# A change to a kernel

A Trainium2 kernel in Tile. Each change is traced through the code before it is run; then its result is given, and at the end why.

## The inputs

From the reference program:

~~~python
D_MODEL = 1024
BATCH = 1
SEQ = 1024
DEPTH = 1
MIX_WIDTH = D_MODEL
SSM_WIDTH = MIX_WIDTH // 2
CONV_WIDTH = MIX_WIDTH - SSM_WIDTH
SSM_GROUP = 16
SSM_N_GROUPS = SSM_WIDTH // SSM_GROUP
SSM_STATE = 64
CONV_HEAD_DIM = 64
CONV_N_HEADS = CONV_WIDTH // CONV_HEAD_DIM
CONV_K = 3
DT_MIN = 0.001
DT_MAX = 0.1
EPS = 1e-6
IN_COLS = 2 * SSM_WIDTH + 4 * CONV_WIDTH
kernel_name = "hybrid_s5_shortconv_parallel_heads"
_drawn_inputs = setup_inputs
def setup_inputs(seed: int = 0) -> dict:
    key = jax.random.key(seed)
    ks = jax.random.split(key, 20)
    f32 = jnp.float32
    x = jax.random.normal(ks[0], (BATCH, SEQ, D_MODEL), f32)
    norm_gain = 1.0 + 0.02 * jax.random.normal(ks[1], (DEPTH, D_MODEL), f32)
    w_in = jax.random.normal(ks[2], (DEPTH, D_MODEL, IN_COLS), f32) * D_MODEL ** -0.5
    n = jnp.arange(SSM_STATE, dtype=f32)
    ssm_a_re = -0.5 + 0.01 * jax.random.normal(ks[3], (DEPTH, SSM_N_GROUPS, SSM_STATE), f32)
    ssm_a_im = math.pi * n + 0.01 * jax.random.normal(ks[4], (DEPTH, SSM_N_GROUPS, SSM_STATE), f32)
    ssm_log_dt = jax.random.uniform(ks[5], (DEPTH, SSM_N_GROUPS), f32,
                                    math.log(DT_MIN), math.log(DT_MAX))
    bscale = (2.0 * SSM_GROUP) ** -0.5
    ssm_b_re = jax.random.normal(ks[6], (DEPTH, SSM_N_GROUPS, SSM_STATE, SSM_GROUP), f32) * bscale
    ssm_b_im = jax.random.normal(ks[7], (DEPTH, SSM_N_GROUPS, SSM_STATE, SSM_GROUP), f32) * bscale
    cscale = (2.0 * SSM_STATE) ** -0.5
    ssm_c_re = jax.random.normal(ks[8], (DEPTH, SSM_N_GROUPS, SSM_GROUP, SSM_STATE), f32) * cscale
    ssm_c_im = jax.random.normal(ks[9], (DEPTH, SSM_N_GROUPS, SSM_GROUP, SSM_STATE), f32) * cscale
    ssm_d = 1.0 + 0.1 * jax.random.normal(ks[10], (DEPTH, SSM_N_GROUPS, SSM_GROUP), f32)
    w_glu = jax.random.normal(ks[11], (DEPTH, SSM_WIDTH, SSM_WIDTH), f32) * SSM_WIDTH ** -0.5
    b_glu = 0.01 * jax.random.normal(ks[12], (DEPTH, SSM_WIDTH), f32)
    conv_w = jax.random.normal(ks[13], (DEPTH, CONV_K, CONV_WIDTH), f32) * CONV_K ** -0.5
    w_out = jax.random.normal(ks[14], (DEPTH, MIX_WIDTH, D_MODEL), f32) * MIX_WIDTH ** -0.5
    final_norm_gain = 1.0 + 0.02 * jax.random.normal(ks[15], (D_MODEL,), f32)
    return {"x": x, "norm_gain": norm_gain, "w_in": w_in,
            "ssm_a_re": ssm_a_re, "ssm_a_im": ssm_a_im, "ssm_log_dt": ssm_log_dt,
            "ssm_b_re": ssm_b_re, "ssm_b_im": ssm_b_im,
            "ssm_c_re": ssm_c_re, "ssm_c_im": ssm_c_im, "ssm_d": ssm_d,
            "w_glu": w_glu, "b_glu": b_glu, "conv_w": conv_w, "w_out": w_out,
            "final_norm_gain": final_norm_gain}
def setup_inputs(seed=0):
    import zlib
    import numpy as np
    out = dict(_drawn_inputs(seed))
    spreads = {}
    factors = {'norm_gain': 3.255,
     'ssm_a_re': 64.0,
     'ssm_a_im': 47.432,
     'ssm_log_dt': 48.88,
     'ssm_b_re': 64.0,
     'ssm_b_im': 64.0,
     'ssm_c_re': 64.0,
     'ssm_c_im': 64.0,
     'ssm_d': 3.412,
     'b_glu': 200.0,
     'final_norm_gain': 23.222}
    for name, (base, spread) in spreads.items():
        noise = np.random.default_rng([zlib.crc32(name.encode()), seed]).standard_normal(out[name].shape)
        drawn = base * np.exp(spread * noise) if base else spread * noise
        out[name] = __import__('jax').numpy.asarray(drawn.astype(out[name].dtype))
    for name, factor in factors.items():
        out[name] = (out[name] * factor).astype(out[name].dtype)
    return out
~~~

## The kernel

This version passes the check below.

~~~python
import itertools
import math
from contextlib import ExitStack
import concourse.bass as bass
import concourse.tile as tile
from concourse import mybir
from concourse._compat import with_exitstack
from concourse.masks import make_identity
F32 = mybir.dt.float32
F32R = mybir.dt.float32r
I32 = mybir.dt.int32
AF = mybir.ActivationFunctionType
ALU = mybir.AluOpType
MUL, ADD, SUB = ALU.mult, ALU.add, ALU.subtract
PSUM = bass.MemoryType.PSUM
DRAM = bass.MemoryType.DRAM
P = 128
D = 1024
L = 1024
T = 8
C = L // T
KT = D // P
NB = 4
G = 8
NG = 32
H = 16
S = 64
EPS = 1e-6
WARM = 34
ORDER = ("p0 0 1 m0 q0 i0 2 p1 3 4 o0 5 m1 q1 i1 6 p2 7 8 o1 z0 m2 q2 i2 9 p3 z1 10 o2 z2 m3 q3 i3 11 z3 12 13 o3 14 z4 15 "
         "z6 z5 z7")
MAGIC = 12582912.0
LOG2E = 1.4426950408889634
def _bits(v, n):
    m, e = math.frexp(v)
    return math.ldexp(round(m * (1 << n)), e - n)
def _parts(v, n, count):
    out = []
    for _ in range(count - 1):
        p = _bits(v, n)
        out.append(p)
        v -= p
    out.append(v)
    return out
@with_exitstack
def hybrid_kernel(ctx: ExitStack, tc, x, norm_gain, w_in, a_re, a_im, log_dt, b_re, b_im,
                  c_re, c_im, d_skip, w_glu, b_glu, conv_w, w_out, final_gain, out):
    nc = tc.nc
    V, A, Q, PE = nc.vector, nc.scalar, nc.gpsimd, nc.tensor
    const = ctx.enter_context(tc.tile_pool(name="const", bufs=1))
    big = ctx.enter_context(tc.tile_pool(name="big", bufs=1))
    wst = ctx.enter_context(tc.tile_pool(name="wst", bufs=2))
    dram = ctx.enter_context(tc.tile_pool(name="dram", bufs=1, space=DRAM))
    pmm = ctx.enter_context(tc.tile_pool(name="pmm", bufs=4, space=PSUM))
    psm = ctx.enter_context(tc.tile_pool(name="psm", bufs=4, space=PSUM))
    x_ci = x[0].rearrange("(c i) d -> c i d", i=T)
    out_ci = out[0].rearrange("(c i) d -> c i d", i=T)
    w_in_k = w_in[0].rearrange("(k p) n -> p k n", p=P)
    ident = const.tile([P, P], F32, name="ident")
    make_identity(nc, ident)
    sgn = const.tile([P, 1], F32, name="sgn")
    V.memset(sgn[0:S], 1.0)
    V.memset(sgn[S:P], -1.0)
    nsgn = const.tile([P, 1], F32, name="nsgn")
    V.memset(nsgn[0:S], -1.0)
    V.memset(nsgn[S:P], 1.0)
    xh = [big.tile([P, KT, 512], F32R, tag=f"xh{k}", name=f"xh{k}") for k in range(2)]
    xl = [big.tile([P, KT, 512], F32R, tag=f"xl{k}", name=f"xl{k}") for k in range(2)]
    def rsqrt_steps(parts):
        vh, y, t = (const.tile([P, 1], F32, tag=f"rs_{q}", name=f"{q}_{rsqrt_steps.n}", bufs=4) for q in ("vh", "y", "t"))
        rsqrt_steps.n += 1
        ops = [lambda: V.tensor_scalar(vh, parts[0], 0.5 / D, 0.5 * EPS, MUL, ADD)]
        for part in parts[1:]:
            ops.append(lambda part=part: V.scalar_tensor_tensor(vh, part, 0.5 / D, vh, MUL, ADD))
        ops.append(lambda: V.tensor_scalar(y.bitcast(I32), vh.bitcast(I32), -0.5, 1593268703.0, MUL, ADD))
        for _ in range(3):
            ops.append(lambda: V.scalar_tensor_tensor(t, y, vh, y, MUL, MUL))
            ops.append(lambda: V.scalar_tensor_tensor(y, t, 1.5, y, SUB, MUL, reverse0=True))
        return ops, y
    rsqrt_steps.n = 0
    def split(hi, lo, src, eng=None):
        A.copy(hi, src)
        (eng or V).tensor_tensor(lo, src, hi.bitcast(F32), SUB)
    def load_raw(c0, nm):
        wr = wst.tile([P, KT, P], F32, tag="wr", name=f"wr{nm}", bufs=2)
        nc.sync.dma_start(wr, w_in_k[:, :, c0:c0 + P])
        return wr
    def split_w(wr, nm, perm=False):
        wh = wst.tile([P, KT, P], F32R, tag="wh", name=f"wh{nm}", bufs=3)
        wl = wst.tile([P, KT, P], F32R, tag="wl", name=f"wl{nm}", bufs=3)
        if perm:
            hv, lv = (w.rearrange("p k (h g) -> p k h g", g=G) for w in (wh, wl))
            split(hv, lv, wr.rearrange("p k (g h) -> p k h g", h=H))
        else:
            split(wh, wl, wr)
        return wh, wl
    def load_w(c0, nm, perm=False):
        with tc.high_priority():
            return split_w(load_raw(c0, nm), nm, perm)
    cvp = tc.alloc_tile_pool(name="cvp", bufs=1, side="right")
    pst = tc.alloc_tile_pool(name="pstage", bufs=1, side="right")
    xw = tc.alloc_tile_pool(name="xw", bufs=1, side="right")
    par = tc.alloc_tile_pool(name="par", bufs=1)
    xpool = tc.alloc_tile_pool(name="xstage", bufs=8)
    cb = big.tile([2 * NG, 3 * S * H], F32, tag="cy", name="cb")
    cb = cb.rearrange("g (r p h) -> g r p h", h=H, r=3)
    craw = pst.tile([NG, 2, H, S], F32, name="craw")
    lam_r = pst.tile([NG, 2, 2, S], F32, name="lam_r")
    ldt = pst.tile([P, NG], F32, name="ldt")
    d_r = pst.tile([NG, H], F32, name="d_r")
    rows = pst.tile([12, P], F32, name="rows")
    rowb = pst.tile([NB, P], F32, name="rowb")
    g1r = pst.tile([KT, P], F32, name="g1r")
    g1 = const.tile([P, KT], F32, name="g1")
    x_t = [xpool.tile([P, D], F32, tag="x", name=f"x{i}") for i in range(T)]
    def halves(i):
        return (slice(0, D // 2), slice(D // 2, D)) if i < 2 else (slice(0, D),)
    def load_x(i):
        for c in halves(i):
            nc.sync.dma_start(x_t[i][:, c], x_ci[:, i, c])
    raw = []
    load_x(0)
    nc.sync.dma_start(g1r, norm_gain[0].rearrange("(k p) -> k p", p=P))
    for i in (1, "w", "w", 2, 3, 4, "w", 5, 6, 7):
        if i == "w":
            raw.append(load_raw(len(raw) * P, f"u{len(raw)}"))
        else:
            load_x(i)
    for d in range(2):
        nc.sync.dma_start(lam_r[:, 0, d, :], a_re[0])
        nc.sync.dma_start(lam_r[:, 1, d, :], a_im[0])
    nc.sync.dma_start(ldt, log_dt[0].partition_broadcast(P))
    nc.sync.dma_start(d_r, d_skip[0])
    nc.sync.dma_start(rows, conv_w[0].rearrange("k (b p) -> (k b) p", p=P))
    nc.sync.dma_start(rowb, b_glu[0].rearrange("(b p) -> b p", p=P))
    rowp = pst.tile([NB, P], F32, name="rowp")
    Q.tensor_copy(rowp.rearrange("b (h g) -> b h g", g=G), rowb.rearrange("b (g h) -> b h g", h=H))
    nc.sync.dma_start(craw[:, 0], c_re[0])
    nc.sync.dma_start(craw[:, 1], c_im[0])
    for k, src in enumerate((b_re, b_im, b_re)):
        nc.sync.dma_start(cb[NG:2 * NG, k], src[0])
        A.copy(cb[0:NG, k], craw[:, k % 2].rearrange("g h p -> g p h"))
    pw = pmm.tile([P, P], F32, tag="mm", name="ps_warm")
    for n in range(WARM):
        PE.transpose(pw, ident, ident)
    ps = pmm.tile([P, KT], F32, tag="mm", name="ps_g1")
    PE.transpose(ps, g1r, ident[0:KT, 0:KT])
    V.tensor_copy(g1, ps)
    sums = {}
    def square(i):
        ss = const.tile([P, 2], F32, tag="ss", name=f"ss{i}", bufs=4)
        sq = big.tile([P, D], F32, tag="ys2", name=f"sq{i}")
        sums[i] = []
        for k, c in enumerate(halves(i)):
            A.activation(sq[:, c], x_t[i][:, c], AF.Square, accum_out=ss[:, k:k + 1])
            sums[i].append(ss[:, k:k + 1])
    def norm(*tiles):
        todo = [rsqrt_steps(sums[i]) for i in tiles]
        for ops in itertools.zip_longest(*[ops for ops, _ in todo]):
            for op in filter(None, ops):
                op()
        for i, (_, r) in zip(tiles, todo):
            if i == 0:
                A.activation(x_t[i], x_t[i], AF.Copy, scale=r)
            else:
                cut = D // 2 if i in (1, 2) else D
                for c in range(0, D, cut):
                    V.tensor_scalar_mul(x_t[i][:, c:c + cut], x_t[i][:, c:c + cut], r)
    def turn(pair):
        pss = [psm.tile([P, 2, 2, P], F32, tag="sm", name=f"ps_x{pair}{q}") for q in range(4)]
        for j in range(2):
            for kt in range(KT):
                PE.transpose(pss[kt // 2][:, kt % 2, j], x_t[2 * pair + j][:, kt * P:(kt + 1) * P], ident)
        return pss
    def gain(pair, pss):
        n = slice(pair % 2 * 256, pair % 2 * 256 + 256)
        for kt in range(KT):
            ps = pss[kt // 2][:, kt % 2].rearrange("p a b -> p (a b)")
            if pair == 0 and kt // 2 % 2:
                V.tensor_scalar_mul(xh[0][:, kt, n], ps, g1[:, kt:kt + 1])
            else:
                A.activation(xh[pair // 2][:, kt, n], ps, AF.Copy, scale=g1[:, kt:kt + 1])
        for kt in range(KT):
            ps, hs = pss[kt // 2][:, kt % 2].rearrange("p a b -> p (a b)"), xh[pair // 2][:, kt, n]
            V.scalar_tensor_tensor(xl[pair // 2][:, kt, n], ps, g1[:, kt:kt + 1], hs.bitcast(F32), MUL, SUB)
    def product(w, half, ps, what, n=slice(0, 512), last=False):
        a, b = {"h": (w[0], xh), "l": (w[1], xh), "x": (w[0], xl)}[what]
        for kt in range(KT):
            PE.matmul(ps[:, n], a[:, kt], b[half][:, kt, n], start=what == "h" and kt == 0, stop=last and kt == KT - 1)
    def project(w, half, nm):
        ps = pmm.tile([P, 512], F32, tag="mm", name=f"mm_{nm}{half}")
        for what in "hxl":
            product(w, half, ps, what, last=what == "l")
        return ps
    uscr = dram.tile([NB, T, P, C], F32, name="uscr")
    yscr = dram.tile([NB, T, P, C], F32, name="yscr")
    zscr = dram.tile([NB, P, L], F32, name="zscr")
    def keep_u(b, half, ps):
        us = xw.tile([P, 4, C], F32, tag="us", name=f"us{b}{half}", bufs=2)
        A.copy(us, ps.rearrange("p (j c) -> p j c", c=C))
        nc.sync.dma_start(uscr[b].rearrange("j q c -> q j c")[:, 4 * half:4 * half + 4], us)
    cw = const.tile([P, 12], F32, name="cw")
    bg = const.tile([P, NB], F32, name="bg")
    lam = par.tile([P, 2, NG], F32, name="lam")
    c1 = par.tile([P, NG, H], F32, name="c1")
    c2 = par.tile([P, NG, H], F32, name="c2")
    b1 = pst.tile([P, NG, H], F32, name="b1")
    b2 = pst.tile([P, NG, H], F32, name="b2")
    dT = par.tile([H, NG], F32, name="dT")
    def transpose_params(part):
        if part == 0:
            ps = psm.tile([P, 2, NG], F32, tag="sm", name="ps_lam")
            for k in range(2):
                PE.transpose(ps[:, k], lam_r[:, k].rearrange("g d p -> g (d p)"), ident[0:NG, 0:NG])
            A.copy(lam, ps)
            ps = psm.tile([P, 16 + NG], F32, tag="sm", name="ps_rows")
            PE.transpose(ps[:, 0:12], rows, ident[0:12, 0:12])
            PE.transpose(ps[:, 12:16], rowp, ident[0:NB, 0:NB])
            PE.transpose(ps[0:H, 16:16 + NG], d_r, ident[0:NG, 0:NG])
            A.copy(cw, ps[:, 0:12])
            A.copy(bg, ps[:, 12:16])
            A.copy(dT, ps[0:H, 16:16 + NG])
            return
        off = part - 1
        for q in range(2):
            hs = slice(q * 8, q * 8 + 8)
            ps = psm.tile([P, 8, 2 * NG], F32, tag="sm", name=f"ps_cb{off}{q}")
            for h in range(8):
                PE.transpose(ps[:, h], cb[:, off:off + 2, :, 8 * q + h].rearrange("g r p -> g (r p)"), ident[0:2 * NG, 0:2 * NG])
            for dst, lo, scale in ((b2 if off else b1, NG, nsgn if off else 1.0), (c2 if off else c1, 0, -1.0 if off else sgn)):
                A.activation(dst[:, :, hs], ps[:, :, lo:lo + NG].rearrange("p h g -> p g h"), AF.Copy, scale=scale)
    uw, ups, turned = {}, {}, {}
    with tc.manual_schedule(engines={mybir.EngineType.PE, mybir.EngineType.Activation, mybir.EngineType.DVE}):
        for what in ("s0 s1 n0 n1 w0 t0 w1 g0 u00h u00l u10h u00x. s2 s3 w2 n23 u10x u10l. s4 t1 u20h u20x u20l. "
                     "g1 s5 n45 s6 s7 n67 u01h u01l u11h u11l u21h u21l t2 u01x. g2 k00 u11x. k10 u21x. k20 "
                     "u02h u02l u12h u12l u22h p0 t3 g3 u22l u02x. u12x. u22x. p1 p2 "
                     "u03h u03l u13h u13l u23h u23l u03x. k01 u13x. k11 u23x. k21").split():
            n = [int(v) for v in what[1:] if v.isdigit()]
            if what[0] == "s":
                square(n[0])
            elif what[0] == "w":
                uw[n[0]] = split_w(raw[n[0]], f"u{n[0]}", True)
            elif what[0] == "n":
                norm(*n)
            elif what[0] == "t":
                turned[n[0]] = turn(n[0])
            elif what[0] == "g":
                gain(n[0], turned[n[0]])
            elif what[0] == "p":
                transpose_params(n[0])
            elif what[0] == "u":
                b, quarter = n
                if quarter % 2 == 0 and what[3] == "h":
                    ups[b] = pmm.tile([P, 512], F32, tag="mm", name=f"mm_u{b}{quarter // 2}")
                product(uw[b], quarter // 2, ups[b], what[3], slice(quarter % 2 * 256, quarter % 2 * 256 + 256), what[-1] == ".")
            else:
                keep_u(n[0], n[1], ups[n[0]])
    xpool.release()
    w = load_w(3 * P, "u3", True)
    for half in range(2):
        keep_u(3, half, project(w, half, "u3"))
    xw.release()
    are, aim = lam[:, 0], lam[:, 1]
    sh = [P, NG]
    def small(nm):
        return par.tile(sh, F32, tag=nm, name=nm)
    def exp(dst, src, nm):
        t = [small(f"e{k}") for k in range(5)]
        xc, k0, r, p, k1 = t
        V.tensor_scalar(xc, src, -160.0, 160.0, ALU.max, ALU.min)
        V.tensor_scalar(k0, xc, LOG2E, MAGIC, MUL, ADD)
        V.tensor_scalar(k0, k0, MAGIC, None, SUB)
        hi, lo = _parts(math.log(2.0), 14, 2)
        V.scalar_tensor_tensor(r, k0, -hi, xc, MUL, ADD)
        V.scalar_tensor_tensor(r, k0, -lo, r, MUL, ADD)
        V.tensor_scalar(p, r, 1.0 / 5040.0, None, MUL)
        for n in (720.0, 120.0, 24.0, 6.0, 2.0, 1.0):
            V.scalar_tensor_tensor(p, p, 1.0 / n, r, ADD, MUL)
        V.tensor_scalar(p, p, 1.0, None, ADD)
        V.tensor_scalar(k1, k0, 0.5, MAGIC, MUL, ADD)
        V.tensor_scalar(k1, k1, MAGIC, None, SUB)
        V.tensor_tensor(k0, k0, k1, SUB)
        V.tensor_scalar(r.bitcast(I32), k1, 127.0, 8388608.0, ADD, MUL)
        V.tensor_scalar(xc.bitcast(I32), k0, 127.0, 8388608.0, ADD, MUL)
        V.tensor_tensor(p, p, r, MUL)
        V.tensor_tensor(dst, p, xc, MUL)
    def sincos(sn, cs, th):
        k0, r, r2, k1 = (small(f"e{k}") for k in range(4))
        src = th
        for period, big_ in ((2048.0 * math.pi, True), (math.pi, False)):
            V.tensor_scalar(k0, src, 1.0 / period, MAGIC, MUL, ADD)
            V.tensor_scalar(k0, k0, MAGIC, None, SUB)
            for part in _parts(period, 11, 3):
                V.scalar_tensor_tensor(r, k0, -part, src, MUL, ADD)
                src = r
        V.tensor_scalar(k1, k0, 0.5, MAGIC, MUL, ADD)
        V.tensor_scalar(k1, k1, MAGIC, None, SUB)
        V.scalar_tensor_tensor(k1, k1, -2.0, k0, MUL, ADD)
        V.tensor_tensor(k1, k1, k1, MUL)
        V.tensor_scalar(k1, k1, -2.0, 1.0, MUL, ADD)
        V.tensor_tensor(r2, r, r, MUL)
        for dst, first in ((sn, 1), (cs, 0)):
            cf = [(-1.0) ** n / math.factorial(2 * n + first) for n in range(8)]
            V.tensor_scalar(dst, r2, cf[7], None, MUL)
            for n in range(6, 0, -1):
                V.scalar_tensor_tensor(dst, dst, cf[n], r2, ADD, MUL)
            if first:
                V.scalar_tensor_tensor(dst, dst, 1.0, r, ADD, MUL)
                V.tensor_tensor(dst, dst, k1, MUL)
            else:
                V.scalar_tensor_tensor(dst, dst, 1.0, k1, ADD, MUL)
    dt, th, mag, sn, cs = (small(n) for n in ("dt", "th", "mag", "sn", "cs"))
    exp(dt, ldt, "dt")
    V.tensor_tensor(th, are, dt, MUL)
    exp(mag, th, "mag")
    V.tensor_tensor(th, aim, dt, MUL)
    sincos(sn, cs, th)
    ap = par.tile([P, 2, NG, T + 1], F32, name="ap")
    V.memset(ap[:, 0, :, 0], 1.0)
    V.memset(ap[:, 1, :, 0], 0.0)
    V.tensor_tensor(ap[:, 0, :, 1], mag, cs, MUL)
    V.tensor_tensor(ap[:, 1, :, 1], mag, sn, MUL)
    t1 = par.tile([P, NG, 4], F32, name="t1")
    for n in (1, 2, 4):
        ar, ai = (ap[:, k, :, 1:1 + n] for k in range(2))
        br, bi = (ap[:, k, :, n:n + 1].to_broadcast([P, NG, n]) for k in range(2))
        dr, di = (ap[:, k, :, 1 + n:1 + 2 * n] for k in range(2))
        tt = t1[:, :, 0:n]
        V.tensor_tensor(dr, ar, br, MUL)
        V.tensor_tensor(tt, ai, bi, MUL)
        V.tensor_tensor(dr, dr, tt, SUB)
        V.tensor_tensor(di, ar, bi, MUL)
        V.tensor_tensor(tt, ai, br, MUL)
        V.tensor_tensor(di, di, tt, ADD)
    apr = par.tile([P, 2, NG, T], F32, name="apr")
    for n in range(T):
        Q.tensor_copy(apr[:, :, :, n], ap[:, :, :, T - 1 - n])
    den, pre, qre, qim, tm = (small(n) for n in ("e0", "e1", "qre", "qim", "e2"))
    V.tensor_tensor(den, are, are, MUL)
    V.tensor_tensor(tm, aim, aim, MUL)
    V.tensor_tensor(den, den, tm, ADD)
    V.reciprocal(den, den)
    V.tensor_scalar(pre, ap[:, 0, :, 1], 1.0, None, SUB)
    pim = ap[:, 1, :, 1]
    V.tensor_tensor(qre, pre, are, MUL)
    V.tensor_tensor(tm, pim, aim, MUL)
    V.tensor_tensor(qre, qre, tm, ADD)
    V.tensor_tensor(qre, qre, den, MUL)
    V.tensor_tensor(qim, pim, are, MUL)
    V.tensor_tensor(tm, pre, aim, MUL)
    V.tensor_tensor(qim, qim, tm, SUB)
    V.tensor_tensor(qim, qim, den, MUL)
    bb = par.tile([P, NG, H], F32, name="bb")
    bs = par.tile([P, NG, H], F32, name="bs")
    tb = pst.tile([P, NG, H], F32, name="tb")
    qr_b, qi_b = (q.unsqueeze(2).to_broadcast([P, NG, H]) for q in (qre, qim))
    V.tensor_tensor(bb, b1, qr_b, MUL)
    V.tensor_tensor(tb, b2, qi_b, MUL)
    V.tensor_tensor(bb, bb, tb, ADD)
    V.tensor_tensor(bs, b2, qr_b, MUL)
    V.tensor_tensor(tb, b1, qi_b, MUL)
    V.tensor_tensor(bs, bs, tb, SUB)
    rho = small("rho")
    V.tensor_tensor(rho, mag, mag, MUL)
    V.tensor_tensor(rho, rho, rho, MUL)
    V.tensor_tensor(rho, rho, rho, MUL)
    rot = pst.tile([P, 2, 7, NG], F32, name="rot")
    for n in range(9):
        c_, s_ = (cs, sn) if n < 3 else (rot[:, 0, n - 3], rot[:, 1, n - 3])
        oc, os_ = (cs, sn) if n < 2 else (rot[:, 0, n - 2], rot[:, 1, n - 2])
        V.tensor_tensor(tm, c_, c_, MUL)
        V.tensor_tensor(den, s_, s_, MUL)
        V.tensor_tensor(pre, c_, s_, MUL)
        V.tensor_tensor(oc, tm, den, SUB)
        V.tensor_scalar(os_, pre, 2.0, None, MUL)
    rotc = par.tile([P, 7, NB, 3, G // 2], F32, name="rotc")
    for k, (src, scale) in enumerate(((0, 1.0), (1, -1.0), (1, 1.0))):
        for half in range(2):
            ps_, gs_ = slice(half * S, half * S + S), slice(half * G // 2, half * G // 2 + G // 2)
            A.activation(rotc[ps_, :, :, k], rot[ps_, src].rearrange("p n (b g) -> p n b g", g=G)[:, :, :, gs_], AF.Copy, scale=scale)
    pst.release()
    ssm = tc.alloc_tile_pool(name="ssm", bufs=1, reuse_waits="tile")
    cy = big.tile([P, NB, L], F32, tag="cy", name="cy")
    def scratch(b, nm, n):
        if b % 2:
            return ssm.tile([P, G, P], F32, tag=nm, name=f"{nm}{b}")
        return big.tile([P, G, P], F32, tag=f"ys{n}", name=f"{nm}{b}")
    toep = [ssm.tile([P, G, P], F32, name=f"tp{k}") for k in range(2)]
    for tp in toep:
        Q.memset(tp, 0.0)
    def ssm_prep(b):
        g0 = b * G
        gs = slice(g0, g0 + G)
        vv = ssm.tile([P, G, T + 1, H], F32, tag="vv", name=f"vv{b}", bufs=2)
        tv = ssm.tile([P, G, T + 1, H], F32, tag="tv", name=f"tv{b}")
        rr = ssm.tile([P, G, T, H], F32, tag="rr", name=f"rr{b}")
        tr = tv[:, :, 0:T]
        bc = [P, G, T, H]
        V.tensor_tensor(rr, bb[:, gs].unsqueeze(2).to_broadcast(bc), apr[:, 0, gs].unsqueeze(3).to_broadcast(bc), MUL)
        V.tensor_tensor(tr, bs[:, gs].unsqueeze(2).to_broadcast(bc), apr[:, 1, gs].unsqueeze(3).to_broadcast(bc), MUL)
        V.tensor_tensor(rr, rr, tr, ADD)
        bc = [P, G, T + 1, H]
        V.tensor_tensor(vv, c1[:, gs].unsqueeze(2).to_broadcast(bc), ap[:, 0, gs].unsqueeze(3).to_broadcast(bc), MUL)
        V.tensor_tensor(tv, c2[:, gs].unsqueeze(2).to_broadcast(bc), ap[:, 1, gs].unsqueeze(3).to_broadcast(bc), MUL)
        V.tensor_tensor(vv, vv, tv, ADD)
        ec = ssm.tile([P, 2, G // 2, C], F32, tag="ec", name=f"ec{b}")
        te = ssm.tile([P, 2, G // 2, C // 2], F32, tag="te", name=f"te{b}")
        V.memset(ec[:, 0, :, 0], 1.0)
        V.memset(ec[:, 1, :, 0], 0.0)
        for n in range(7):
            ln = 1 << n
            dst = ec[:, :, :, ln:2 * ln]
            for k in range(2):
                V.tensor_tensor(te[:, k, :, 0:ln], ec[:, 1 - k, :, 0:ln], rotc[:, n, b, 1 + k].unsqueeze(2).to_broadcast([P, G // 2, ln]), MUL)
            V.tensor_tensor(dst, ec[:, :, :, 0:ln], rotc[:, n, b, 0].unsqueeze(1).unsqueeze(3).to_broadcast([P, 2, G // 2, ln]), MUL)
            V.tensor_tensor(dst, dst, te[:, :, :, 0:ln], ADD)
        ee = ssm.tile([P, 2, G, C], F32, tag="ee", name=f"ee{b}")
        for half in range(2):
            for to in range(2):
                nc.sync.dma_start(ee[to * S:to * S + S, :, half * G // 2:half * G // 2 + G // 2], ec[half * S:half * S + S])
        return vv, ee, rr
    def ssm_inject(b, prep):
        vv, ee, rr = prep
        w1 = scratch(b, "w1", 3)
        for q in range(2):
            ps = psm.tile([P, 4, P], F32, tag="sm", name=f"ps_w1{b}{q}")
            for g in range(4):
                PE.transpose(ps[:, g], rr[:, 4 * q + g].rearrange("p t h -> p (t h)"), ident)
            A.copy(w1[:, 4 * q:4 * q + 4], ps)
        return w1
    def ssm_lags(b, prep):
        g0 = b * G
        gs = slice(g0, g0 + G)
        vv, ee, rr = prep
        kp = ssm.tile([H, G, T, H], F32, tag="kp", name=f"kp{b}")
        for q in range(2):
            ps = psm.tile([H, 4, P], F32, tag="sm", name=f"ps_k{b}{q}")
            for g in range(4):
                PE.matmul(ps[:, g], bb[:, g0 + 4 * q + g], vv[:, 4 * q + g, 0:T].rearrange("p t h -> p (t h)"),
                          start=True, stop=True)
            A.copy(kp[:, 4 * q:4 * q + 4], ps.rearrange("p g (t h) -> p g t h", h=H))
        dd = ssm.tile([H, G, H], F32, tag="dd", name=f"dd{b}")
        V.tensor_tensor(dd, dT[:, gs].unsqueeze(2).to_broadcast([H, G, H]),
                        ident[0:H, 0:H].unsqueeze(1).to_broadcast([H, G, H]), MUL)
        V.tensor_tensor(kp[:, :, 0], kp[:, :, 0], dd, ADD)
        tp = toep[b % 2]
        for j in range(T):
            nc.sync.dma_start(tp[H * j:H * j + H, :, H * j:P], kp.rearrange("p g t h -> p g (t h)")[:, :, 0:P - H * j])
        return tp
    def ssm_in(b, prep, w1):
        g0 = b * G
        vv, ee, rr = prep
        u2 = scratch(b, "u2", 0)
        nc.sync.dma_start(u2.rearrange("p g c -> p (g c)"), uscr[b].rearrange("j (h g) c -> (j h) (g c)", g=G))
        xa = scratch(b, "xa", 1)
        xb = scratch(b, "xb", 2)
        lo, up = slice(0, S), slice(S, P)
        for q in range(2):
            gs = slice(4 * q, 4 * q + 4)
            ps = psm.tile([P, 4, C], F32, tag="sm", name=f"ps_s{b}{q}")
            for g in range(4 * q, 4 * q + 4):
                PE.matmul(ps[:, g - 4 * q], w1[:, g], u2[:, g], start=True, stop=True)
            A.copy(xb[lo, gs], ps[up])
            A.activation(xb[up, gs], ps[lo], AF.Copy, scale=-1.0)
            V.tensor_tensor(xa[:, gs], ps, ee[:, 0, gs], MUL)
            V.tensor_tensor(xb[:, gs], xb[:, gs], ee[:, 1, gs], MUL)
            V.tensor_tensor(xa[:, gs], xa[:, gs], xb[:, gs], ADD)
            for g in range(4 * q, 4 * q + 4):
                V.tensor_tensor_scan(xa[:, g], rho[:, g0 + g:g0 + g + 1].to_broadcast([P, C]), xa[:, g], 0.0, MUL, ADD)
            A.activation(xb[lo, gs], xa[up, gs], AF.Copy, scale=-1.0)
            A.copy(xb[up, gs], xa[lo, gs])
        for q in range(2):
            gs = slice(4 * q, 4 * q + 4)
            V.tensor_tensor(xa[:, gs], xa[:, gs], ee[:, 0, gs], MUL)
            V.tensor_tensor(xb[:, gs], xb[:, gs], ee[:, 1, gs], MUL)
            V.tensor_tensor(xa[:, gs], xa[:, gs], xb[:, gs], ADD)
        return u2, xa, xb
    def ssm_out(b, prep, tp, st):
        vv = prep[0]
        u2, xa, xb = st
        for q in range(2):
            ps = psm.tile([P, 4, C], F32, tag="sm", name=f"ps_y{b}{q}")
            for k in range(4):
                g = 4 * q + k
                PE.matmul(ps[:, k], tp[:, g], u2[:, g], start=True, stop=False)
                PE.matmul(ps[:, k, 1:C], vv[:, g, 1:T + 1].rearrange("p t h -> p (t h)"), xa[:, g, 0:C - 1],
                          start=False, stop=True)
            t = xb[:, 4 * q:4 * q + 4]
            A.activation(t, ps, AF.Square)
            V.tensor_scalar(t, t, 0.044715, 1.0, MUL, ADD)
            V.tensor_tensor(t, t, ps, MUL)
            A.activation(t, t, AF.Sigmoid, scale=2.0 * math.sqrt(2.0 / math.pi))
            V.tensor_tensor(t, t, ps, MUL)
        nc.sync.dma_start(yscr[b].rearrange("i (h g) c -> (i h) (g c)", g=G), xb.rearrange("p g c -> p (g c)"))
    cv = {}
    def conv_hc(b, half):
        c0 = 2 * 512 + b * P
        if half == 0:
            vp = cvp.tile([P, T + 2, C], F32, tag="vp", name=f"vp{b}")
            cv[b] = vp, load_w(c0, f"h{b}"), load_w(c0 + 1024, f"c{b}")
        vp, w_h, w_c = cv[b]
        ph = project(w_h, half, f"h{b}")
        hs = cvp.tile([P, 512], F32, tag="ev", name=f"hs{b}{half}", bufs=3)
        A.copy(hs, ph)
        pc = project(w_c, half, f"c{b}")
        V.tensor_tensor(vp[:, 2 + 4 * half:6 + 4 * half].rearrange("p i c -> p (i c)"), hs, pc, MUL)
        if half == 0:
            return
        yb = cy[:, b]
        V.memset(vp[:, 0:2, 0], 0.0)
        V.tensor_copy(vp[:, 0:2, 1:C], vp[:, T:T + 2, 0:C - 1])
        A.activation(yb, vp[:, 0:T].rearrange("p i c -> p (i c)"), AF.Copy, scale=cw[:, b:b + 1])
        for k in (1, 2):
            V.scalar_tensor_tensor(yb, vp[:, k:k + T].rearrange("p i c -> p (i c)"), cw[:, 4 * k + b:4 * k + b + 1], yb, MUL, ADD)
    def conv_bz(b, half):
        c0 = 2 * 512 + b * P
        yb = cy[:, b]
        if half == 0:
            cv[b] = load_w(c0 + 512, f"b{b}"), load_w(c0 + 1536, f"z{b}")
        w_b, w_z = cv[b]
        n = slice(half * 512, half * 512 + 512)
        pb = project(w_b, half, f"b{b}")
        V.tensor_tensor(yb[:, n], yb[:, n], pb, MUL)
        pz = project(w_z, half, f"z{b}")
        sg = cvp.tile([P, 512], F32, tag="ev", name=f"sg{b}{half}", bufs=3)
        A.activation(sg, pz, AF.Sigmoid)
        V.tensor_tensor(sg, sg, pz, MUL)
        Q.tensor_tensor(yb[:, n], yb[:, n], sg, MUL)
    zw = {}
    def gate_z(b, half):
        if half == 0:
            zw[b] = load_w(512 + b * P, f"zs{b}", True)
        pz = project(zw[b], half, f"zs{b}")
        sg = cvp.tile([P, 512], F32, tag="ev", name=f"sgs{b}{half}", bufs=3)
        A.activation(sg, pz, AF.Sigmoid)
        V.tensor_tensor(sg, sg, pz, MUL)
        nc.sync.dma_start(zscr[b][:, half * 512:half * 512 + 512], sg)
    prep, inj, lags, st = {}, {}, {}, {}
    for what in ORDER.split():
        n = int(what.lstrip("pmiqoz"))
        if what[0] == "p":
            prep[n] = ssm_prep(n)
        elif what[0] == "m":
            inj[n] = ssm_inject(n, prep[n])
        elif what[0] == "q":
            lags[n] = ssm_lags(n, prep[n])
        elif what[0] == "i":
            with tc.high_priority():
                st[n] = ssm_in(n, prep[n], inj[n])
        elif what[0] == "o":
            ssm_out(n, prep[n], lags[n], st[n])
        elif what[0] == "z":
            gate_z(n // 2, n % 2)
        else:
            (conv_bz if n & 2 else conv_hc)(n // 4, n % 2)
    ssm.release()
    par.release()
    cvp.release()
    ph2 = tc.alloc_tile_pool(name="ph2", bufs=1, reuse_waits="tile")
    sh, sl = (ph2.tile([P, NB, L], F32R, name=f"s{k}") for k in "hl")
    wg = ph2.tile([P, 2, NB, 512], F32R, tag="wg", name="wg")
    ch, cl = (ph2.tile([P, NB, L], F32R, name=f"c{k}") for k in "hl")
    sp = tc.alloc_tile_pool(name="sp", bufs=2, reuse_waits="tile")
    def load_rows(view, k, ncol, nm):
        wr = wst.tile([P, ncol], F32, tag="wr", name=f"wr{nm}")
        nc.sync.dma_start(wr, view[k * P:k * P + P].rearrange("(g h) n -> h g n", h=H))
        return wr
    for k in range(NB):
        wr = load_rows(w_glu[0], k, 512, f"g{k}")
        hv, lv = (wg[:, m, k].rearrange("p (e h g) -> p e h g", h=H, g=G) for m in range(2))
        split(hv, lv, wr.rearrange("p (e g h) -> p e h g", h=H, g=G))
    ys = [big.tile([P, T, C], F32, tag=f"ys{b}", name=f"ys{b}") for b in range(NB)]
    for b in range(NB):
        nc.sync.dma_start(ys[b], yscr[b].rearrange("i q c -> q i c"))
        ys[b] = ys[b].rearrange("p i c -> p (i c)")
        for half in range(2):
            n = slice(half * 512, half * 512 + 512)
            split(sh[:, b, n], sl[:, b, n], ys[b][:, n], V if half else Q)
    woh, wol = [None] * 2, [None] * 2
    def load_out(part):
        woh[part] = big.tile([P, NB, D], F32R, tag="xh0" if part else "xh1", name=f"woh{part}")
        wol[part] = big.tile([P, NB, D], F32R, tag="xl0" if part else "xl1", name=f"wol{part}")
        for k in range(NB):
            if part:
                wr = wst.tile([P, D], F32, tag="wr", name=f"wro{k}")
                nc.sync.dma_start(wr, w_out[0, 512 + k * P:512 + k * P + P])
            else:
                wr = load_rows(w_out[0], k, D, f"os{k}")
            split(woh[part][:, k], wol[part][:, k], wr, V)
    for b in range(NB):
        split(ch[:, b], cl[:, b], cy[:, b], V)
    load_out(1)
    for half in range(2):
        n = slice(half * 512, half * 512 + 512)
        zt = [sp.tile([P, 512], F32, tag="zt", name=f"zt{e}{half}", bufs=4) for e in range(NB)]
        for e in range(NB):
            nc.sync.dma_start(zt[e], zscr[e][:, n])
            ps = pmm.tile([P, 512], F32, tag="mm", name=f"glu{e}{half}")
            es = slice(e * P, e * P + P)
            for m, (a, y) in enumerate(((0, sh), (1, sh), (0, sl))):
                for k in range(NB):
                    PE.matmul(ps, wg[:, a, k, es], y[:, k, n], start=m + k == 0, stop=m == 2 and k == NB - 1)
            sg = sp.tile([P, 512], F32, tag="sg", name=f"sgl{e}{half}")
            A.activation(sg, ps, AF.Sigmoid, bias=bg[:, e:e + 1])
            V.tensor_tensor(zt[e], zt[e], ys[e][:, n], MUL)
            V.tensor_tensor(ys[e][:, n], zt[e], sg, MUL)
        for e in range(NB):
            split(sh[:, e, n], sl[:, e, n], ys[e][:, n], V)
        if half == 0:
            load_out(0)
    x4 = big.tile([P, 4, D], F32, tag="cy", name="x4")
    sqs = ph2.tile([P, 3, D], F32, tag="wg", name="sqs")
    sq, g2b, xg = sqs[:, 0], sqs[:, 1], sqs[:, 2]
    nc.sync.dma_start(g2b, final_gain.partition_broadcast(P))
    for i in range(T):
        last = i == T - 1
        xr = x4[:, i % 4]
        nc.sync.dma_start(xr, x_ci[:, i, :])
        ns = slice(i * P, i * P + P)
        cuts = (0, 512, 768, D) if last else (0, 512, D)
        cols = [slice(a, b) for a, b in zip(cuts, cuts[1:])]
        pss = [pmm.tile([P, 512], F32, tag="mm", name=f"o{i}{q}") for q in range(len(cols))]
        order = [(k, q) for k in (4, 5, 6, 7, 0, 1, 2, 3) for q in range(len(cols))]
        if last:
            order.sort(key=lambda kq: kq[1])
        for k, q in order:
            yh, yl = (sh, sl) if k < NB else (ch, cl)
            wh, wl = woh[k // NB], wol[k // NB]
            k4, c = k % NB, cols[q]
            ps = pss[q][:, 0:c.stop - c.start]
            PE.matmul(ps, yh[:, k4, ns], wh[:, k4, c], start=k == 4, stop=False)
            PE.matmul(ps, yh[:, k4, ns], wl[:, k4, c], start=False, stop=False)
            PE.matmul(ps, yl[:, k4, ns], wh[:, k4, c], start=False, stop=k == 3)
        part = sp.tile([P, 4], F32, tag="ss2", name=f"ssp{i}")
        for q, c in enumerate(cols):
            V.tensor_tensor(xr[:, c], xr[:, c], pss[q][:, 0:c.stop - c.start], ADD)
            A.activation(sq[:, c], xr[:, c], AF.Square, accum_out=part[:, q:q + 1])
            if last:
                Q.tensor_tensor(xg[:, c], xr[:, c], g2b[:, c], MUL)
            if q == 0:
                steps, r = rsqrt_steps([part[:, q:q + 1] for q in range(len(cols))])
            steps.pop(0)()
        for step in steps:
            step()
        if last:
            A.activation(xr[:, 512:D], xg[:, 512:D], AF.Copy, scale=r)
            V.tensor_scalar_mul(xr[:, 0:512], xg[:, 0:512], r)
            nc.sync.dma_start(out_ci[:, i, 0:512], xr[:, 0:512])
            nc.scalar.dma_start(out_ci[:, i, 512:D], xr[:, 512:D])
        else:
            V.scalar_tensor_tensor(xr, xr, r, g2b, MUL, MUL)
            nc.sync.dma_start(out_ci[:, i, :], xr)
    sp.release()
    ph2.release()
_INS = ['x', 'norm_gain', 'w_in', 'ssm_a_re', 'ssm_a_im', 'ssm_log_dt', 'ssm_b_re', 'ssm_b_im', 'ssm_c_re', 'ssm_c_im',
        'ssm_d', 'w_glu', 'b_glu', 'conv_w', 'w_out', 'final_norm_gain']
_OUTS = [((1, 1024, 1024), 'float32')]
def kernel(**inputs):
    import numpy as _np
    import concourse.bacc as _bacc
    import concourse.tile as _tile
    from concourse import mybir as _mybir
    from concourse.bass_utils import run_bass_kernel_spmd as _run
    nc = _bacc.Bacc("TRN2", target_bir_lowering=False, num_devices=1, dynamic_dma_scratch_size=1024)
    arrays, args = {}, []
    for name in _INS:
        a = _np.ascontiguousarray(inputs[name])
        arrays[f"in_{name}_dram"] = a
        args.append(nc.dram_tensor(f"in_{name}_dram", a.shape, _mybir.dt.from_np(a.dtype), kind="ExternalInput").ap())
    for i, (shape, dtype) in enumerate(_OUTS):
        dt = _mybir.dt.from_np(_np.dtype(dtype))
        args.append(nc.dram_tensor(f"out_{i}_dram", shape, dt, kind="ExternalOutput").ap())
    with _tile.TileContext(nc) as tc:
        hybrid_kernel(tc, *args)
    r = _run(nc, [arrays], core_ids=[0])
    got = tuple(r.results[0][f"out_{i}_dram"] for i in range(len(_OUTS)))
    return got[0]
~~~

## The check

Each version is built for the chip and then run in the instruction-level simulator with its race detector on. The run must end, and the outputs must be finite and agree with the reference within bounds. A version can fail by a data race, a semaphore race, a deadlock, NaN or inf, wrong values, a read of memory that it has not written, or a refusal by the build. The simulator fills memory that was never written with NaN and refuses most reads of bytes that still belong to an earlier tile. Tile gives a tile its slot at its first write; tiles of one tag take their slots in the order in which the code first writes them, while other ready work may be reordered; a deadlock over slots is found when the kernel is built. The race detector takes semaphore waits and drains, with what follows from them, as order. Queue order serves between TensorE's matmuls and transposes, except in the row-tile case below; on another engine it does not order a compute instruction's write after an earlier compute instruction's read, whatever the distance. It also counts as data races, when nothing orders them, two engines on one PSUM bank and 32-partition quadrant, reads included; two matmuls from different row tiles of one tiling mode into one bank and quadrant; and two Pool instructions in which different Q7 cores both read or both write the same 16 partitions, the cores being counted from each operand's start partition. A wait on an engine's compute instruction covers its earlier compute instructions. Most reads of SBUF or PSUM bytes last written under another tensor's name are refused, padding included.

## Change 1, to the kernel above

~~~diff
--- before.py
+++ after.py
@@ -26,7 +26,10 @@
 H = 16
 S = 64
 EPS = 1e-6
-WARM = 34
+WARM = (26, 8, 14)
+START = ("s0 w0 c n0 s1 W0 n1 W1 w1 t0 L0 g0 L1 U010hl x0 u010x. W2 s2 s3 W3 L2 n23 u20hx u30hx L3 t1 u230l. g1 s4 x1 s5 n45 "
+         "U01231h u01lx. k00 u11lx. k10 t2 u21lx. k20 u31lx. k30 g2 s6 x2 s7 n67 U01232h u0123l u0123x. p0 t3 g3 x3 p1 p2 "
+         "U01233h u03lx. k01 u13lx. k11 u23lx. k21 u33lx. k31")
 ORDER = ("p0 0 1 m0 q0 i0 2 p1 3 4 o0 5 m1 q1 i1 6 p2 7 8 o1 z0 m2 q2 i2 9 p3 z1 10 o2 z2 m3 q3 i3 11 z3 12 13 o3 14 z4 15 "
          "z6 z5 z7")
 MAGIC = 12582912.0
@@ -85,18 +88,13 @@
         wr = wst.tile([P, KT, P], F32, tag="wr", name=f"wr{nm}", bufs=2)
         nc.sync.dma_start(wr, w_in_k[:, :, c0:c0 + P])
         return wr
-    def split_w(wr, nm, perm=False):
-        wh = wst.tile([P, KT, P], F32R, tag="wh", name=f"wh{nm}", bufs=3)
-        wl = wst.tile([P, KT, P], F32R, tag="wl", name=f"wl{nm}", bufs=3)
-        if perm:
-            hv, lv = (w.rearrange("p k (h g) -> p k h g", g=G) for w in (wh, wl))
-            split(hv, lv, wr.rearrange("p k (g h) -> p k h g", h=H))
-        else:
+    def load_w(c0, nm):
+        with tc.high_priority():
+            wr = load_raw(c0, nm)
+            wh = wst.tile([P, KT, P], F32R, tag="wh", name=f"wh{nm}", bufs=3)
+            wl = wst.tile([P, KT, P], F32R, tag="wl", name=f"wl{nm}", bufs=3)
             split(wh, wl, wr)
-        return wh, wl
-    def load_w(c0, nm, perm=False):
-        with tc.high_priority():
-            return split_w(load_raw(c0, nm), nm, perm)
+            return wh, wl
     cvp = tc.alloc_tile_pool(name="cvp", bufs=1, side="right")
     pst = tc.alloc_tile_pool(name="pstage", bufs=1, side="right")
     xw = tc.alloc_tile_pool(name="xw", bufs=1, side="right")
@@ -121,9 +119,13 @@
     raw = []
     load_x(0)
     nc.sync.dma_start(g1r, norm_gain[0].rearrange("(k p) -> k p", p=P))
-    for i in (1, "w", "w", 2, 3, 4, "w", 5, 6, 7):
+    for i in (1, "w", "w", 2, 3, "w", "w", 4, 5, 6, 7):
         if i == "w":
-            raw.append(load_raw(len(raw) * P, f"u{len(raw)}"))
+            n = len(raw)
+            wr = (wst.tile([P, KT, P], F32, tag="wr", name=f"wru{n}", bufs=2) if n < 2 else
+                  big.tile([P, KT, P], F32, tag="ys1" if n == 2 else "ys3", name=f"wru{n}"))
+            nc.sync.dma_start(wr, w_in_k[:, :, n * P:n * P + P])
+            raw.append(wr)
         else:
             load_x(i)
     for d in range(2):
@@ -133,19 +135,15 @@
     nc.sync.dma_start(d_r, d_skip[0])
     nc.sync.dma_start(rows, conv_w[0].rearrange("k (b p) -> (k b) p", p=P))
     nc.sync.dma_start(rowb, b_glu[0].rearrange("(b p) -> b p", p=P))
-    rowp = pst.tile([NB, P], F32, name="rowp")
-    Q.tensor_copy(rowp.rearrange("b (h g) -> b h g", g=G), rowb.rearrange("b (g h) -> b h g", h=H))
     nc.sync.dma_start(craw[:, 0], c_re[0])
     nc.sync.dma_start(craw[:, 1], c_im[0])
     for k, src in enumerate((b_re, b_im, b_re)):
         nc.sync.dma_start(cb[NG:2 * NG, k], src[0])
         A.copy(cb[0:NG, k], craw[:, k % 2].rearrange("g h p -> g p h"))
     pw = pmm.tile([P, P], F32, tag="mm", name="ps_warm")
-    for n in range(WARM):
-        PE.transpose(pw, ident, ident)
-    ps = pmm.tile([P, KT], F32, tag="mm", name="ps_g1")
-    PE.transpose(ps, g1r, ident[0:KT, 0:KT])
-    V.tensor_copy(g1, ps)
+    def warm(count):
+        for n in range(count):
+            PE.transpose(pw, ident, ident)
     sums = {}
     def square(i):
         ss = const.tile([P, 2], F32, tag="ss", name=f"ss{i}", bufs=4)
@@ -160,15 +158,14 @@
             for op in filter(None, ops):
                 op()
         for i, (_, r) in zip(tiles, todo):
-            if i == 0:
-                A.activation(x_t[i], x_t[i], AF.Copy, scale=r)
-            else:
-                cut = D // 2 if i in (1, 2) else D
-                for c in range(0, D, cut):
-                    V.tensor_scalar_mul(x_t[i][:, c:c + cut], x_t[i][:, c:c + cut], r)
+            cut = D // 2 if i < 4 else D
+            for c in range(0, D, cut):
+                V.tensor_scalar_mul(x_t[i][:, c:c + cut], x_t[i][:, c:c + cut], r)
     def turn(pair):
         pss = [psm.tile([P, 2, 2, P], F32, tag="sm", name=f"ps_x{pair}{q}") for q in range(4)]
         for j in range(2):
+            if pair == 0 and j == 1:
+                warm(WARM[2])
             for kt in range(KT):
                 PE.transpose(pss[kt // 2][:, kt % 2, j], x_t[2 * pair + j][:, kt * P:(kt + 1) * P], ident)
         return pss
@@ -176,16 +173,15 @@
         n = slice(pair % 2 * 256, pair % 2 * 256 + 256)
         for kt in range(KT):
             ps = pss[kt // 2][:, kt % 2].rearrange("p a b -> p (a b)")
-            if pair == 0 and kt // 2 % 2:
-                V.tensor_scalar_mul(xh[0][:, kt, n], ps, g1[:, kt:kt + 1])
-            else:
-                A.activation(xh[pair // 2][:, kt, n], ps, AF.Copy, scale=g1[:, kt:kt + 1])
+            A.activation(xh[pair // 2][:, kt, n], ps, AF.Copy, scale=g1[:, kt:kt + 1])
+    def rest(pair, pss):
+        n = slice(pair % 2 * 256, pair % 2 * 256 + 256)
         for kt in range(KT):
             ps, hs = pss[kt // 2][:, kt % 2].rearrange("p a b -> p (a b)"), xh[pair // 2][:, kt, n]
             V.scalar_tensor_tensor(xl[pair // 2][:, kt, n], ps, g1[:, kt:kt + 1], hs.bitcast(F32), MUL, SUB)
-    def product(w, half, ps, what, n=slice(0, 512), last=False):
+    def product(w, half, ps, what, n=slice(0, 512), last=False, kts=range(KT)):
         a, b = {"h": (w[0], xh), "l": (w[1], xh), "x": (w[0], xl)}[what]
-        for kt in range(KT):
+        for kt in kts:
             PE.matmul(ps[:, n], a[:, kt], b[half][:, kt, n], start=what == "h" and kt == 0, stop=last and kt == KT - 1)
     def project(w, half, nm):
         ps = pmm.tile([P, 512], F32, tag="mm", name=f"mm_{nm}{half}")
@@ -198,7 +194,8 @@
     def keep_u(b, half, ps):
         us = xw.tile([P, 4, C], F32, tag="us", name=f"us{b}{half}", bufs=2)
         A.copy(us, ps.rearrange("p (j c) -> p j c", c=C))
-        nc.sync.dma_start(uscr[b].rearrange("j q c -> q j c")[:, 4 * half:4 * half + 4], us)
+        for j in range(4):
+            nc.sync.dma_start(uscr[b, 4 * half + j].rearrange("(h g) c -> g h c", g=G), us[:, j])
     cw = const.tile([P, 12], F32, name="cw")
     bg = const.tile([P, NB], F32, name="bg")
     lam = par.tile([P, 2, NG], F32, name="lam")
@@ -215,7 +212,7 @@
             A.copy(lam, ps)
             ps = psm.tile([P, 16 + NG], F32, tag="sm", name="ps_rows")
             PE.transpose(ps[:, 0:12], rows, ident[0:12, 0:12])
-            PE.transpose(ps[:, 12:16], rowp, ident[0:NB, 0:NB])
+            PE.transpose(ps[:, 12:16], rowb, ident[0:NB, 0:NB])
             PE.transpose(ps[0:H, 16:16 + NG], d_r, ident[0:NG, 0:NG])
             A.copy(cw, ps[:, 0:12])
             A.copy(bg, ps[:, 12:16])
@@ -231,34 +228,49 @@
                 A.activation(dst[:, :, hs], ps[:, :, lo:lo + NG].rearrange("p h g -> p g h"), AF.Copy, scale=scale)
     uw, ups, turned = {}, {}, {}
     with tc.manual_schedule(engines={mybir.EngineType.PE, mybir.EngineType.Activation, mybir.EngineType.DVE}):
-        for what in ("s0 s1 n0 n1 w0 t0 w1 g0 u00h u00l u10h u00x. s2 s3 w2 n23 u10x u10l. s4 t1 u20h u20x u20l. "
-                     "g1 s5 n45 s6 s7 n67 u01h u01l u11h u11l u21h u21l t2 u01x. g2 k00 u11x. k10 u21x. k20 "
-                     "u02h u02l u12h u12l u22h p0 t3 g3 u22l u02x. u12x. u22x. p1 p2 "
-                     "u03h u03l u13h u13l u23h u23l u03x. k01 u13x. k11 u23x. k21").split():
+        for what in START.split():
             n = [int(v) for v in what[1:] if v.isdigit()]
             if what[0] == "s":
                 square(n[0])
             elif what[0] == "w":
-                uw[n[0]] = split_w(raw[n[0]], f"u{n[0]}", True)
+                warm(WARM[n[0]])
+            elif what[0] == "c":
+                ps = pmm.tile([P, KT], F32, tag="mm", name="ps_g1")
+                PE.transpose(ps, g1r, ident[0:KT, 0:KT])
+                V.tensor_copy(g1, ps)
+            elif what[0] == "W":
+                pools = [(wst, "wh", 3), (wst, "wl", 3)] if n[0] < 3 else [(big, "ys0", 1), (wst, "wr", 2)]
+                uw[n[0]] = [pool.tile([P, KT, P], F32R, tag=tag, name=f"{m}u{n[0]}", bufs=bufs)
+                            for m, (pool, tag, bufs) in zip(("wh", "wl"), pools)]
+                A.copy(uw[n[0]][0], raw[n[0]])
+            elif what[0] == "L":
+                V.tensor_tensor(uw[n[0]][1], raw[n[0]], uw[n[0]][0].bitcast(F32), SUB)
             elif what[0] == "n":
                 norm(*n)
             elif what[0] == "t":
                 turned[n[0]] = turn(n[0])
             elif what[0] == "g":
                 gain(n[0], turned[n[0]])
+            elif what[0] == "x":
+                rest(n[0], turned[n[0]])
             elif what[0] == "p":
                 transpose_params(n[0])
-            elif what[0] == "u":
-                b, quarter = n
-                if quarter % 2 == 0 and what[3] == "h":
-                    ups[b] = pmm.tile([P, 512], F32, tag="mm", name=f"mm_u{b}{quarter // 2}")
-                product(uw[b], quarter // 2, ups[b], what[3], slice(quarter % 2 * 256, quarter % 2 * 256 + 256), what[-1] == ".")
+            elif what[0] in "uU":
+                blocks, quarter = n[:-1], n[-1]
+                cols = slice(quarter % 2 * 256, quarter % 2 * 256 + 256)
+                parts = what.strip("uU0123.")
+                for b in blocks:
+                    if quarter % 2 == 0 and "h" in parts:
+                        ups[b] = pmm.tile([P, 512], F32, tag="mm", name=f"mm_u{b}{quarter // 2}")
+                if what[0] == "u":
+                    todo = [(b, part, range(KT)) for b in blocks for part in parts]
+                else:
+                    todo = [(b, part, [kt]) for kt in range(KT) for b in blocks for part in parts]
+                for b, part, kts in todo:
+                    product(uw[b], quarter // 2, ups[b], part, cols, what[-1] == "." and part == parts[-1], kts)
             else:
                 keep_u(n[0], n[1], ups[n[0]])
     xpool.release()
-    w = load_w(3 * P, "u3", True)
-    for half in range(2):
-        keep_u(3, half, project(w, half, "u3"))
     xw.release()
     are, aim = lam[:, 0], lam[:, 1]
     sh = [P, NG]
@@ -529,7 +541,7 @@
     zw = {}
     def gate_z(b, half):
         if half == 0:
-            zw[b] = load_w(512 + b * P, f"zs{b}", True)
+            zw[b] = load_w(512 + b * P, f"zs{b}")
         pz = project(zw[b], half, f"zs{b}")
         sg = cvp.tile([P, 512], F32, tag="ev", name=f"sgs{b}{half}", bufs=3)
         A.activation(sg, pz, AF.Sigmoid)
@@ -561,17 +573,14 @@
     wg = ph2.tile([P, 2, NB, 512], F32R, tag="wg", name="wg")
     ch, cl = (ph2.tile([P, NB, L], F32R, name=f"c{k}") for k in "hl")
     sp = tc.alloc_tile_pool(name="sp", bufs=2, reuse_waits="tile")
-    def load_rows(view, k, ncol, nm):
-        wr = wst.tile([P, ncol], F32, tag="wr", name=f"wr{nm}")
-        nc.sync.dma_start(wr, view[k * P:k * P + P].rearrange("(g h) n -> h g n", h=H))
-        return wr
     for k in range(NB):
-        wr = load_rows(w_glu[0], k, 512, f"g{k}")
-        hv, lv = (wg[:, m, k].rearrange("p (e h g) -> p e h g", h=H, g=G) for m in range(2))
-        split(hv, lv, wr.rearrange("p (e g h) -> p e h g", h=H, g=G))
+        wr = wst.tile([P, 512], F32, tag="wr", name=f"wrg{k}")
+        nc.sync.dma_start(wr, w_glu[0, k * P:k * P + P])
+        split(wg[:, 0, k], wg[:, 1, k], wr)
     ys = [big.tile([P, T, C], F32, tag=f"ys{b}", name=f"ys{b}") for b in range(NB)]
     for b in range(NB):
-        nc.sync.dma_start(ys[b], yscr[b].rearrange("i q c -> q i c"))
+        for i in range(T):
+            nc.sync.dma_start(ys[b][:, i], yscr[b, i].rearrange("(h g) c -> g h c", g=G))
         ys[b] = ys[b].rearrange("p i c -> p (i c)")
         for half in range(2):
             n = slice(half * 512, half * 512 + 512)
@@ -581,11 +590,8 @@
         woh[part] = big.tile([P, NB, D], F32R, tag="xh0" if part else "xh1", name=f"woh{part}")
         wol[part] = big.tile([P, NB, D], F32R, tag="xl0" if part else "xl1", name=f"wol{part}")
         for k in range(NB):
-            if part:
-                wr = wst.tile([P, D], F32, tag="wr", name=f"wro{k}")
-                nc.sync.dma_start(wr, w_out[0, 512 + k * P:512 + k * P + P])
-            else:
-                wr = load_rows(w_out[0], k, D, f"os{k}")
+            wr = wst.tile([P, D], F32, tag="wr", name=f"wro{part}{k}")
+            nc.sync.dma_start(wr, w_out[0, 512 * part + k * P:512 * part + k * P + P])
             split(woh[part][:, k], wol[part][:, k], wr, V)
     for b in range(NB):
         split(ch[:, b], cl[:, b], cy[:, b], V)
~~~

### Trace

1. The diff in order.
   - `WARM` becomes a tuple and `START` holds the schedule.
   - `load_w` loses `perm`.
   - `raw` gains a fourth block. Blocks 2 and 3 sit in big tags `ys1` and `ys3`.
   - `rowp` goes, and warm-up and `g1` move into the schedule.
   - `norm` scales only on VectorE. `gain` is split into `gain` (xh) and `rest` (xl). `product` takes `kts`.
   - `keep_u` stores four permuted slabs into `uscr`.
   - The schedule loop is reparsed. Tokens `W`/`L` fill `wh`/`wl`, and block 3 uses tags `ys0` and `wr`.
   - The trailing block-3 projection goes.
   - `gate_z`, `w_glu`, the `ys` load and `w_out` use natural channel order.

2. Slots of the staged weights. Each is [128, 8, 128] in 4-byte elements, or 4096 bytes per partition, the size of the later `ys` tiles. `wr` (bufs=2) holds wru0 and wru1, and the third writer is `wlu3` at `L3`. Does anything still read wru0 then? `W0` and `L0` both precede `L3`, so the slot is free. `ys0` holds whu3 until block 3's last matmul, and its next tile is u2 of `ssm_in(0)`, which is written after the manual block. Square scratch is in `ys2`, a different tag. No cycle appears.

3. PSUM slots in `pmm`, bufs=4: ps_warm, ps_g1, mm_u00, mm_u10. `u20hx` takes the slot of ps_g1, which `V.tensor_copy(g1, ps)` has already read. `u30hx` takes that of ps_warm, last written by `warm(WARM[2])` inside `t0`. Four new tiles are needed at `U01232h`, after k00, k10, k20 and k30 have read the old ones. In `psm`, t1 follows g0 and x0, t2 follows g1 and x1, p0 and t3 follow x2, and p1 follows x3. The slots close in order.

4. Permutation. `us` row p now holds natural channel p = 16g+h. `uscr[b, 4 * half + j].rearrange("(h g) c -> g h c", g=G)` walks g outer and h inner, so row p lands at row 8h+g. `ssm_in` reads `"j (h g) c -> (j h) (g c)"`, which fits. On return `ys[b][:, i]` reads `yscr[b, i]` through the same view, so ys is natural. Gate, bias (`rowb`), `w_glu` rows and columns, and `w_out` rows are all natural too. Both sides agree.

5. Parser, first tokens. `n` collects every digit of `what[1:]`, and `blocks, quarter = n[:-1], n[-1]`. `U010hl` gives digits 0,1,0, so blocks [0,1], quarter 0, parts "hl". W0, W1, L0, L1 and g0 all come earlier in `START`. `u010x.` gives blocks [0,1], quarter 0, part x, after `x0`. `u20hx` and `u30hx` give blocks [2] and [3], quarter 0, and `u230l.` gives blocks [2,3], quarter 0. Quarter 0 receives h, l and x for all four blocks.

6. Middle tokens. `U01231h` gives blocks [0,1,2,3], quarter 1, h, with the columns 256:512 of xh[0] written by `g1`. `u01lx.` gives block [0], quarter 1, and likewise u11, u21 and u31. xl[0] at 256:512 comes from `x1`, placed before `U01231h`. Its `start` clears the bits of the whole bank on the written quadrants but leaves quarter 0's data, as the Trainium skill's PSUM page states. Quarter 0 is complete by then, so this closes.

7. The third quarter. `U01232h` gives digits 0,1,2,3,2: blocks [0,1,2,3], quarter 2, half 1, columns 0:256. Its data come from `g2`, earlier. Next stands `u0123l`. Its digits are 0,1,2,3, so are the blocks really four? By `n[:-1], n[-1]` they are [0,1,2] and the quarter is 3. `what.strip("uU0123.")` leaves "l". So this runs `product(uw[b], 1, ups[b], "l", slice(256, 512), ...)` for b = 0, 1, 2.

8. Who has written the operand? `product` with "l" reads `b[half][:, kt, n]`, that is `xh[1][:, kt, 256:512]`. The only producer before the final phase is `gain(3, ...)`, with `n = slice(3 % 2 * 256, ...)` = 256:512 of xh[1]. In `START` the tail reads `U01232h u0123l u0123x. p0 t3 g3 x3`, so g3 comes two steps after. PE and Activation are both under `manual_schedule` in code order, and these reads are traced before the write, so the dependency can only be write-after-read. Nothing earlier used those bytes: `xh1` is its own tag, allocated once until `woh` later.

9. The next token, `u0123x.`, does the same with `xl[1][:, kt, 256:512]`, produced only by `rest(3)` at `x3`, also later. For kt = 0, the middle kt = 4 and kt = 7 the columns are the same unwritten range, 24 matmuls per token. Bytes never written hold NaN in the simulator.

10. Would the NaN reach an output? The affected PSUM columns are 256:512 of mm_u01, mm_u11 and mm_u21. `U01233h` later starts with `start=True` at kt 0 on exactly those columns, overwriting them. The NaN in that accumulator is then discarded, so the outputs might be finite, but the reads have already occurred.

11. Remaining effect. Quarter 2 (columns 0:256 of half 1) never gets an l or x product for any of the four blocks, so u there carries only the rounded high-part product. That is a loss of accuracy in a quarter of the sequence steps, met later than the reads. Quarter 3 itself is complete: `U01233h`, then u03, u13, u23 and u33 with "lx.".

12. Weighing. Slots and the permutation hold. The certain fault on every schedule is tokens `u0123l` and `u0123x.` parsing as quarter 3 and reading halves of xh[1] and xl[1] before `g3` and `x3` write them. Precision loss in quarter 2 comes second. The forecast is a refusal for reading memory never written. NaN in PSUM is the nearest alternative label, and wrong values the next.

Verdict before the run: it reads memory that it has not written, or goes out of bounds (chance of passing: 3 in 100).

### Result

The version read memory that it had not written, or went out of bounds.

~~~text
RuntimeError: Attempt to read data for sbuf tensor xh1_84 (id: 10) accessed memory that's uninitialized
~~~

## Trying a fix

Steps 7 and 8 found this fault: the uninitialized `xh1_84` is the tile `xh1` that `u0123l` reads too early. `u0123x.` has the same slip on `xl1`. Each token lacks its quarter digit 2, so both need it, which also supplies the products missing in step 11.

~~~diff
--- before.py
+++ after.py
@@ -29,5 +29,5 @@
 WARM = (26, 8, 14)
 START = ("s0 w0 c n0 s1 W0 n1 W1 w1 t0 L0 g0 L1 U010hl x0 u010x. W2 s2 s3 W3 L2 n23 u20hx u30hx L3 t1 u230l. g1 s4 x1 s5 n45 "
-         "U01231h u01lx. k00 u11lx. k10 t2 u21lx. k20 u31lx. k30 g2 s6 x2 s7 n67 U01232h u0123l u0123x. p0 t3 g3 x3 p1 p2 "
+         "U01231h u01lx. k00 u11lx. k10 t2 u21lx. k20 u31lx. k30 g2 s6 x2 s7 n67 U01232h u01232l u01232x. p0 t3 g3 x3 p1 p2 "
          "U01233h u03lx. k01 u13lx. k11 u23lx. k21 u33lx. k31")
 ORDER = ("p0 0 1 m0 q0 i0 2 p1 3 4 o0 5 m1 q1 i1 6 p2 7 8 o1 z0 m2 q2 i2 9 p3 z1 10 o2 z2 m3 q3 i3 11 z3 12 13 o3 14 z4 15 "
~~~

The tokens now parse as blocks 0 to 3 and quarter 2, columns 0:256 of `xh[1]` and `xl[1]`, which `g2` and `x2` have written. All three products finish before `U01233h` clears the bank's written bits. No tile or slot is added, only 16 more matmuls. The remaining risk is a fault in the permuted DMAs that this early refusal hid; the traced order of channels makes it unlikely. Chance of passing: 88 in 100.

The patched version passed the check.

The pass confirms that `u01232l u01232x.` ends the refusal and that the patched version holds no other fault that the check finds. It cures the fault and adds no ordering; it gives up none of the change, and quarter 2 gains its l and x products. The forecast's 16 more matmuls recounts: 64 in place of 48. The size of the error without those products was not measured, and the patched version was not run on a chip.

## Why change 1 failed

The deciding rule is the check's own: a matmul's read of memory that the version has not written is refused, so a later `start` that would discard the products does not excuse it. Before the change, each `u` token held one block digit and one quarter digit, as in `u02l`, so a block could not be taken for the quarter.

On a chip (not run) the stale products would fall in columns 256:512, which `U01233h` overwrites through its `start` matmuls, by the `first_mm` rule of the Trainium skill's PSUM page. The mistake still harms the result: columns 0:256 of half 1 would keep only the h product in all four blocks. By how much is not run.

The trace in hindsight. The forecast was right. Steps 7 and 8 decided it. Step 8 is false in "g3 comes two steps after": in `u0123l u0123x. p0 t3 g3`, it is four tokens after `u0123l` and three after `u0123x.`. Step 3's "`u20hx` takes the slot of ps_g1" is a guess about which freed slot is handed out, though nothing rests on it. Step 9's 24 matmuls per token recounts correctly as 3 blocks times 8. The second fault, quarter 2 without its l and x products (step 11), is absent from the patched version. That version's pass also settles, for the simulator, the questions over slots, banks and permutation in steps 2 to 4.

To carry over. When a change packs a schedule into digit strings whose last digit has a different role, expand each token through the parser and check that its operand columns have a writer earlier in the string and that every quarter gets all its parts.
